# A change to a kernel

A Trainium2 kernel in Tile. Each change is traced through the code before it is run; then its result is given, and at the end why.

## The inputs

From the reference program:

~~~python
D_MODEL = 1024
BATCH = 1
SEQ = 512
DEPTH = 1
D_RNN = 1344
RNN_BLOCKS = 16
RNN_BLOCK_W = D_RNN // RNN_BLOCKS
RNN_CONV_W = 4
LRU_C = 8.0
N_HEADS = 16
N_KV = 4
HEAD_DIM = 64
GROUP = N_HEADS // N_KV
CMP_LEN = 32
CMP_STRIDE = 16
CMP_HIDDEN = 128
SEL_LEN = 64
N_SELECT = 16
WINDOW = 512
Q_BLOCK = 64
D_FF = 3 * D_MODEL
FFN_CONV_W = 3
EPS = 1e-6
NEG = -1e30
FORCE = 1e6
kernel_name = 'hybrid_rglru_nsa_convffn'
_drawn_inputs = setup_inputs
def setup_inputs(seed: int = 0) -> dict:
    key = jax.random.key(seed)
    k = jax.random.split(key, 28)
    def nrm(kk, shape, scale):
        return jax.random.normal(kk, shape, jnp.float32) * scale
    d, hd = D_MODEL, HEAD_DIM
    n_in = 2 * D_RNN + N_HEADS * hd + 6 * N_KV * hd + 3 * N_HEADS + 2 * d
    u = jax.random.uniform(k[9], (D_RNN,), jnp.float32, 0.9, 0.999)
    sg = u ** (1.0 / LRU_C)
    lam = jnp.log(sg) - jnp.log1p(-sg)
    return {
        'x': nrm(k[0], (BATCH, SEQ, d), 1.0),
        'norm1_g': 1.0 + nrm(k[1], (d,), 0.02),
        'w_in': nrm(k[2], (d, n_in), d ** -0.5),
        'rnn_conv_w': nrm(k[3], (RNN_CONV_W, D_RNN), RNN_CONV_W ** -0.5),
        'rnn_conv_b': nrm(k[4], (D_RNN,), 0.02),
        'rg_w_a': nrm(k[5], (RNN_BLOCKS, RNN_BLOCK_W, RNN_BLOCK_W), RNN_BLOCK_W ** -0.5),
        'rg_b_a': nrm(k[6], (D_RNN,), 0.02),
        'rg_w_x': nrm(k[7], (RNN_BLOCKS, RNN_BLOCK_W, RNN_BLOCK_W), RNN_BLOCK_W ** -0.5),
        'rg_b_x': nrm(k[8], (D_RNN,), 0.02),
        'lru_lambda': lam,
        'w_rnn_out': nrm(k[10], (D_RNN, d), D_RNN ** -0.5),
        'q_norm_g': 1.0 + nrm(k[11], (hd,), 0.02),
        'k_cmp_norm_g': 1.0 + nrm(k[12], (hd,), 0.02),
        'k_slc_norm_g': 1.0 + nrm(k[13], (hd,), 0.02),
        'k_win_norm_g': 1.0 + nrm(k[14], (hd,), 0.02),
        'cmp_pe_k': nrm(k[15], (CMP_LEN, hd), 0.1),
        'cmp_w1_k': nrm(k[16], (CMP_LEN * hd, CMP_HIDDEN), (CMP_LEN * hd) ** -0.5),
        'cmp_w2_k': nrm(k[17], (CMP_HIDDEN, hd), CMP_HIDDEN ** -0.5),
        'cmp_pe_v': nrm(k[18], (CMP_LEN, hd), 0.1),
        'cmp_w1_v': nrm(k[19], (CMP_LEN * hd, CMP_HIDDEN), (CMP_LEN * hd) ** -0.5),
        'cmp_w2_v': nrm(k[20], (CMP_HIDDEN, hd), CMP_HIDDEN ** -0.5),
        'w_attn_out': nrm(k[21], (N_HEADS * hd, d), (N_HEADS * hd) ** -0.5),
        'w_out': nrm(k[22], (d, d), d ** -0.5),
        'norm2_g': 1.0 + nrm(k[23], (d,), 0.02),
        'w_up': nrm(k[24], (d, 2 * D_FF), d ** -0.5),
        'ffn_conv_w': nrm(k[25], (FFN_CONV_W, 2 * D_FF), FFN_CONV_W ** -0.5),
        'ffn_conv_b': nrm(k[26], (2 * D_FF,), 0.02),
        'w_down': nrm(k[27], (D_FF, d), D_FF ** -0.5),
    }
def setup_inputs(seed=0):
    import zlib
    import numpy as np
    out = dict(_drawn_inputs(seed))
    spreads = {}
    factors = {'norm1_g': 6.662,
     'rg_b_a': 24.75,
     'rg_b_x': 8.0,
     'q_norm_g': 8.0,
     'k_cmp_norm_g': 50.155,
     'k_slc_norm_g': 8.0,
     'k_win_norm_g': 8.0,
     'cmp_pe_k': 8.0,
     'cmp_pe_v': 27.536,
     'norm2_g': 15.532,
     'ffn_conv_b': 15.375,
     'rnn_conv_b': 3.635}
    for name, (base, spread) in spreads.items():
        noise = np.random.default_rng([zlib.crc32(name.encode()), seed]).standard_normal(out[name].shape)
        drawn = base * np.exp(spread * noise) if base else spread * noise
        out[name] = jnp.asarray(drawn.astype(out[name].dtype))
    for name, factor in factors.items():
        out[name] = (out[name] * factor).astype(out[name].dtype)
    return out
~~~

## The kernel

This version passes the check below. Parts that the changes do not touch are left out, as marked.

~~~python
from contextlib import ExitStack, nullcontext
import numpy as np
import concourse.bass as bass
import concourse.tile as tile
from concourse import mybir
F32 = mybir.dt.float32
F32R = mybir.dt.float32r
I32 = mybir.dt.int32
AF = mybir.ActivationFunctionType
ALU = mybir.AluOpType
AX = mybir.AxisListType
PSUM = bass.MemoryType.PSUM
S = 512
D = 1024
D_RNN = 1344
D_FF = 3072
CH = 126
NCH = 11
NEG = -8e30
EPS = 1e-6
KO = D // 128
FC = D_FF // 128
P_G1, P_G2, P_KS, P_KW, P_KC, P_QG = 0, 8, 16, 17, 18, 19
P_CW, P_CB, P_BA, P_BX, P_LAM = 20, 64, 75, 86, 97
P_FW, P_FB = 108, 252
NP_ = 300
C_ID, C_ONE, C_MASK, C_CM, C_C01, C_BO, C_RM, C_HL = 0, 128, 256, 768, 896, 1024, 1026, 1030
NC_ = 1032
FILLS = [("q", 2), ("q", 3), ("qn", 1), ("k", 1), ("mga", 0), ("mga", 1), ("q", 4), ("q", 5), ("kf", 2), ("qn", 2),
         ("v", 1), ("mga", 2), ("q", 6), ("mga", 3), ("q", 7), ("qn", 3)]
FILLS += [("mga", 4), ("kf", 3)] + [("mga", c) for c in range(5, 8)] + [("mgr", c) for c in range(8)]
FILL_RATE = 1.8
PRO = 5
FILL_MORE = {(0, 0): 2, (0, 1): 1.5, (1, 5): 0.8, (4, 0): 0.8, (4, 1): 1.5, (4, 2): 1.2, (4, 3): 0.5, (7, 3): 1, (8, 0): 2, (12, 1): 2, (15, 1): 1}
FILL_CP = 1.2
LAG = 2
STEPS = (1, 1, 2, 2, 0, 0)
CMP_AT, CSTEP = 3, 4
MS_L0, MS_L, KL1, KL2, QN_L = 4, 3, 12, 14, 6
MS1, RT1, SQ_W = 3, 8, 4
VP0 = 4
HPRI = 200
DVE_LO = (("q", 0), ("w1v", 0))
NPL = 6
DLAST = 2
SUM_AT, SUM_RATE = 20, ((43, 1.0), (66, 2.4), (82, 16.0), (116, 2.0), (999, 3.0))
WLEAD = 2
EARLY = "mmSSSmmSSmmm"
RNN_STEPS = ("rx0 rx1 rx2 rx3 rg0 rx4 rx5 rg1 scan0 rgate0 rgate1 rg2 rgate2 rgate3 rx6 gelu0 rx7 rgate4 rgate5 rg3 "
             "scan1 rx8 rx9 rgate6 rx10 rgate7 gelu1 rgate8 rg4 rg5 scan2 rgate9 gelu2")
RNN_STEPS = [(s.rstrip("0123456789"), int(s.lstrip("abcdefghijklmnopqrstuvwxyz"))) for s in RNN_STEPS.split()]
MERGE = ("roa0 roa1 roa2 rob0 a0 a1 roa3 b0 b1 roa4 rob1 a2 b2 roa5 a3 b3 roa6 rob2 a4 b4 a5 b5 roa7 rob3 "
# ... lines 53 to 77 left out
PLAN = weight_plan()
WIDX = {(n, c): i for i, (n, c, _) in enumerate(PLAN)}
def drain(g):
    while True:
        try:
            next(g)
        except StopIteration as e:
            return e.value
def rows(c):
    return min(CH, D_RNN - CH * c)
class Kern:
    def __init__(self, tc, nc, a, out):
        self.tc, self.nc, self.a, self.out = tc, nc, a, out
        self.wpos = 0
        self.wpri = 0
        self.pool_lo = False
        self.wready = {}
        self.sum_steps = self.sums()
        self.sum_at = SUM_AT
        self.sum_done = NPL - 1
        self.rp2 = None
    def wtiles(self, rp=None, one=True):
        one = one and rp is not None
        raw = (rp or self.wp).tile([128, 1024], F32, name="wraw", bufs=1 if one else 2)
        hi = self.wp.tile([128, 1024], F32R, name="whi", bufs=3)
        lo = self.wp.tile([128, 1024], F32R, name="wlo", bufs=3)
        return raw, hi, lo
    def _wprep(self, i, rp=None, pri=None):
        nc = self.nc
        name, c, n = PLAN[i]
        more = self.rp2 if rp is None and i % 2 else None
        if name == "w2":
            raw = self.ea.tile([128, n], F32, name="w2r")
            hi, lo = (self.wp.tile([128, 1024], F32R, name=t, bufs=3) for t in ("whi", "wlo"))
        else:
            raw, hi, lo = self.wtiles(rp or more, more is None)
        w = self.a["w"][i, :, :n]
        if name in ("u1", "u2", "u3"):
            while self.sum_done < c:
                next(self.sum_steps)
            s = lambda n: self.ws[c][32 * n:32 * n + 32].rearrange("r (p x) -> (r p) x", p=4)
            q = {"u1": ((0, 512, w[:, 0:512]), (512, 1024, s(3))),
                 "u2": ((0, 512, s(0)), (512, 1024, s(1))),
                 "u3": ((0, 512, s(2)), (512, 1024, w[:, 512:1024]))}[name]
        else:
            q = ((0, n, w),)
        for o, e, src in q:
            dma = nc.sync.dma_start(raw[:, o:e], src)
        while self.sum_at <= i:
            with self.tc.issue_after(dma.ins):
                next(self.sum_steps, None)
            self.sum_at += next(r for n, r in SUM_RATE if self.sum_at < n)
        with self.tc.high_priority(self.wpri if pri is None else pri):
            self.last_hi = nc.scalar.copy(hi[:, :n], raw[:, :n])
            if self.pool_lo and (name, c) not in DVE_LO:
                for o in range(0, n, 256):
                    e = slice(o, min(o + 256, n))
                    nc.gpsimd.tensor_sub(lo[:, e], raw[:, e], hi[:, e].bitcast(F32))
            else:
                e = 512 if name == "rob" else n
                nc.vector.tensor_sub(lo[:, :e], raw[:, :e], hi[:, :e].bitcast(F32))
        if name == "rob":
            r = rows(NCH - 1)
            b = lambda x: x[:r, 512:].rearrange("p (m b c) -> p m b c", m=2, b=2)[:, :, 1]
            with self.tc.high_priority(HPRI):
                nc.vector.tensor_sub(b(hi), b(raw), b(hi).bitcast(F32))
        if name == "rg" and n == 1024:
            x = hi[:, 512:]
            with self.tc.high_priority(HPRI):
                nc.scalar.activation(x, x.bitcast(F32), AF.Copy, scale=self.cc[:, C_HL:C_HL + 1])
                nc.vector.scalar_tensor_tensor(x, lo[:, 512:].bitcast(F32), self.cc[:, C_HL + 1:C_HL + 2],
                                               x.bitcast(F32), ALU.mult, ALU.add)
        self.wready[(name, c)] = (hi, lo)
    def w(self, name, c, ahead=1):
        i = WIDX[(name, c)]
        while self.wpos <= min(i + ahead, len(PLAN) - 1):
            self._wprep(self.wpos)
            self.wpos += 1
        return self.wready.pop((name, c))
    def mm3(self, ps, wt, cols, rhs, first, last, rows=128):
        nc = self.nc
        wh, wl = (w[:rows, cols] for w in wt)
        xh, xl = (x[:rows] for x in rhs)
        nc.tensor.matmul(ps, wh, xh, start=first, stop=False)
        nc.tensor.matmul(ps, wh, xl, start=False, stop=False)
        nc.tensor.matmul(ps, wl, xh, start=False, stop=last)
    def proj_g(self, name, c):
        wt = self.w(name, c)
        ps = self.mmps()
        for k in range(KO):
            self.mm3(ps, wt, slice(128 * k, 128 * k + 128), (self.xh[:, k], self.xl[:, k]), k == 0, k == KO - 1)
            yield
        return ps
    def mmps(self):
        if self.early is None:
            return self.ps.tile([128, S], F32, name="mm", bufs=self.mmb)
        tag = EARLY[self.early]
        self.early += 1
        return self.ps.tile([128, S], F32, name="em", tag={"m": "mm", "S": "S"}[tag], bufs={"m": 2, "S": 3}[tag])
    def proj(self, name, c):
        return drain(self.proj_g(name, c))
    def split(self, hi, lo, src):
        self.nc.scalar.copy(hi, src)
        self.nc.vector.tensor_sub(lo, src, hi.bitcast(F32))
    def rsqrt(self, y, m, t):
        v = self.nc.vector
        v.tensor_scalar(y.bitcast(I32), m.bitcast(I32), -0.5, 1597463007.0, op0=ALU.mult, op1=ALU.add)
        v.tensor_mul(t, y, y)
        v.tensor_mul(t, t, m)
        v.scalar_tensor_tensor(t, t, -10.0 / 3, t, ALU.add, ALU.mult)
        v.scalar_tensor_tensor(y, t, 5.0, y, ALU.add, ALU.mult)
        v.tensor_mul(t, y, y)
        v.scalar_tensor_tensor(t, t, -0.5 * (3.0 / 8) ** 3, m, ALU.mult, ALU.mult)
        v.scalar_tensor_tensor(y, t, 1.5 * 3.0 / 8, y, ALU.add, ALU.mult)
    def norm_in(self, k, x, gcol):
        nc = self.nc
        g = self.pp[:, gcol + k:gcol + k + 1]
        nc.scalar.activation(self.xh[:, k], x, AF.Copy, scale=g)
        return nc.vector.scalar_tensor_tensor(self.xl[:, k], x, g, self.xh[:, k].bitcast(F32), ALU.mult, ALU.subtract)
    def norm_sq(self, k, x, pool):
        nc = self.nc
        if k == 0:
            self.sqa = pool.tile([128, S], F32, name="sqa")
            nc.scalar.activation(self.sqa, x, AF.Square)
        else:
            sq = pool.tile([128, S], F32, name="sq", bufs=2)
            nc.scalar.activation(sq, x, AF.Square)
            nc.gpsimd.tensor_tensor(self.sqa, self.sqa, sq, ALU.add)
    def build(self):
        tc, nc, a = self.tc, self.nc, self.a
        tp = lambda name, **kw: tc.tile_pool(name=name, bufs=1, reuse_waits="tile", **kw)
        L = ExitStack()
        with L:
            L.enter_context(tp("rpad", side="right")).tile([128, 56], F32, name="rpad")
# ... lines 212 to 214 left out
            drp = self.drp = L.enter_context(tc.tile_pool(name="drp", bufs=1, space=bass.MemoryType.DRAM))
            self.mg = {}
            for n in ("mga", "mgr"):
                for c in range(8):
                    self.mg[n, c] = drp.tile([128, S], F32, name=f"{n}{c}")
            self.pp = self.cst.tile([128, NP_], F32, name="pp")
            self.cc = self.cst.tile([128, NC_], F32, name="cc")
            self.ones = self.cst.tile([128, 128], F32R, name="ones")
            self.rstd = self.cst.tile([128, S], F32, name="rstd")
            self.rstdt = self.cst.tile([128, 4], F32, name="rstdt")
            nc.scalar.dma_start(self.pp, a["pp"])
            self.ident = self.cc[:, C_ID:C_ID + 128]
            self.xh = xp.tile([128, KO, S], F32R, name="xh")
            self.xl = xp.tile([128, KO, S], F32R, name="xl")
            R2 = ExitStack()
            with R2:
                with tp("at") as self.at, ExitStack() as at_ps, tc.manual_schedule(engines={mybir.EngineType.PE}):
# ... lines 232 to 234 left out
                    with tp("ea1", side="right") as self.ea:
                        pss = self.norm1()
                    with tp("ea2", side="right") as self.ea:
                        self.before_heads(pss)
                    self.early = None
                    otp = R2.enter_context(tp("otp", side="right"))
                    self.ot = otp.tile([128, KO, S], F32, name="ot")
# ... lines 242 to 251 left out
                self.ma = mgp.tile([128, KO, S], F32, name="ma")
                PB = ExitStack()
# ... lines 254 to 257 left out
            with tp("hgp", side="right") as self.hgp:
                self.hgh, self.hgl = {}, {}
                self.wpri = HPRI
                with tp("rnn") as self.rn:
                    self.rnn()
                self.wpri = 0
                with tp("mrg") as self.mr:
                    self.mh = self.mr.tile([128, KO, S], F32R, name="mh")
                    self.ml = self.mr.tile([128, KO, S], F32R, name="ml")
                    self.merge()
                    self.xn = mgp.tile([128, KO, S], F32, name="xn", tag="ma")
# ... lines 269 to 272 left out
    def run(self, g):
        while True:
            try:
                next(g)
            except StopIteration as e:
                return e.value
            self.tick()
    def norm1(self):
# ... lines 281 to 284 left out
        x = at.tile([128, KO, S], F32, name="x")
        msp = self.ps.tile([128, S], F32, name="msp", tag="O", bufs=1)
        warm = self.ea.tile([128, S], F32R, name="warm")
        nc.vector.memset(warm.bitcast(F32), 0.0)
        wt = [self.wtiles(), self.wtiles()]
        n = 256
        c = [slice(n * j, n * j + n) for j in range(4)]
        for j in range(4):
            for i in range(2):
                nc.sync.dma_start(wt[i][0][:, c[j]], a["w"][i, :, c[j]])
                nc.sync.dma_start(x[:, 2 * j + i], a["x"][:, 2 * j + i])
        for _ in range(10):
            nc.tensor.matmul(msp, warm[:, 0:128], warm, start=True, stop=True)
        nc.vector.memset(self.ones.bitcast(F32), 1.0)
        pss = [self.mmps() for _ in range(2)]
        for j in range(4):
            for i in range(2):
                k = 2 * j + i
                raw, hi, lo = wt[i]
                self.split(hi[:, c[j]], lo[:, c[j]], raw[:, c[j]])
                xl = self.norm_in(k, x[:, k], P_G1)
                if i == 1:
                    for kk in (k - 1, k):
                        for ps, w in zip(pss, wt):
                            self.mm3(ps, w[1:], slice(128 * kk, 128 * kk + 128), (self.xh[:, kk], self.xl[:, kk]),
                                     kk == 0, kk == KO - 1)
# ... lines 311 to 314 left out
        sqa = at.tile([128, S], F32, name="sqa")
        for k in range(KO):
            if k == SQ_W:
                self._wprep(3)
                self.wpos = 4
            sq = sqa if k == 0 else at.tile([128, S], F32, name="sq", bufs=3)
            with self.tc.issue_after(self.last_hi.ins):
                nc.scalar.activation(sq, x[:, k], AF.Square)
            if k:
                with self.tc.issue_after(xl.ins):
                    nc.vector.tensor_tensor(sqa, sqa, sq, ALU.add)
        self.rstd2t = self.cst.tile([128, 4], F32, name="rstd2t")
        e = at.tile([128, 4, 128], F32, name="rse")
        def token_rstd():
            ms = msp[:, 0:8].rearrange("p (t c) -> p t c", t=4)
            for t in range(4):
                nc.tensor.matmul(ms[:, t], sqa[:, 128 * t:128 * t + 128], self.cc[:, C_ONE:C_ONE + 2],
                                 start=True, stop=True)
            m = at.tile([128, 4], F32, name="rsm")
            w = at.tile([128, 4], F32, name="rsw")
            with self.tc.high_priority(HPRI):
                nc.vector.tensor_scalar(m, ms[:, :, 0], 1.0 / D, EPS, op0=ALU.mult, op1=ALU.add)
                self.rsqrt(self.rstdt, m, w)
                nc.scalar.copy(e, self.rstdt.rearrange("p (t o) -> p t o", o=1).to_broadcast([128, 4, 128]))
            nc.vector.scalar_tensor_tensor(self.rstd2t, self.rstdt, 1.0 / 64, self.rstdt, ALU.mult, ALU.mult)
        def row_rstd():
            pt = self.ps.tile([128, S], F32, name="T", bufs=2)
            for t in range(4):
                nc.tensor.transpose(pt[:, 128 * t:128 * t + 128], e[:, t], self.ident)
            with self.tc.high_priority(HPRI):
                nc.scalar.copy(self.rstd, pt)
        self.later(KO + MS1, token_rstd)
        self.later(KO + RT1, row_rstd)
        for c in range(2):
            pss.append(self.run(self.proj_g("vc", c)))
        return pss
    def before_heads(self, pss):
        nc, at = self.nc, self.at
        self.gkq = self.cst.tile([128, 3], F32, name="gkq")
        nc.vector.tensor_scalar(self.gkq, self.pp[:, P_KS:P_KS + 3], self.pp[:, P_QG:P_QG + 1], None, op0=ALU.mult)
        self.G = at.tile([128, 4, 48], F32, name="G")
        self.kfull, self.kraw, self.qs, self.rq, self.V, self.qms = {}, {}, {}, {}, {}, {}
        self.compress_in("k", pss[:2])
        self.compress_in("v", pss[2:])
# ... lines 359 to 362 left out
        for g in range(2):
            for x in range(2):
                self.later(1, lambda g=g, x=x: self.k_fin(g, x))
        self.run(self.compress_hid("v"))
        self.run(self.q_proj(1))
        self.later(4, lambda: self.q_norm(0))
        v = self.v_pair0()
        for _ in range(VP0):
# ... lines 371 to 373 left out
        self.run(v)
    def later(self, n, f, short=False):
        self.queue.append([n, f, short])
    def tick(self):
        for e in self.queue:
            e[0] -= 1
        self.due(0 if self.gather else len(self.queue))
    def due(self, n):
        while self.queue and self.queue[0][0] <= 0 and (n or not self.queue[0][2]):
            n -= self.queue[0][2]
            self.queue.pop(0)[1]()
    def short_ps(self, shape):
        tag, n = ("S", 3) if self.gather else ("T", 2)
        return self.ps.tile(shape, F32, name="sp", tag=tag, bufs=n)
    def heads(self):
# ... lines 389 to 391 left out
        def fill(n):
            due[0] += n
            while due[0] >= 1:
                due[0] -= 1
                next(fills, None)
                self.tick()
# ... lines 398 to 408 left out
        def mid():
            self.due(1)
            next(cs, None)
        for h in range(16):
            nx = self.scores(h + 1) if h < 15 else iter(())
            at = self.attend(h, cur, mid)
            for step, ns in enumerate(STEPS):
                if step == (CSTEP if h else CSTEP + 1) and h % 4 == 0:
                    self.cmp_probs(h // 4)
                    fill(FILL_CP)
                if step == CMP_AT and h % 4 == 3 and h < 15:
                    cs = self.cmp_scores(h // 4 + 1)
                next(at, None)
# ... lines 422 to 429 left out
    def fills(self):
        nc = self.nc
        for kind, c in FILLS:
            if kind == "q":
                yield from self.q_proj(c)
            elif kind == "qn":
                self.later(QN_L, lambda c=c: self.q_norm(c))
            elif kind == "k":
                yield from self.k_pair(c)
            elif kind == "kf":
                self.later(1, lambda c=c: self.k_fin(c, 0))
                self.later(4, lambda c=c: self.k_fin(c, 1))
            elif kind == "v":
                yield from self.v_pair(c)
            else:
                ps = yield from self.proj_g(kind, c)
                g = self.mgo.tile([128, S], F32, name="mgo", bufs=2)
                if kind == "mga":
                    nc.scalar.copy(g, ps)
                else:
                    nc.vector.tensor_mul(g, ps, self.rstd)
                nc.sync.dma_start(self.mg[kind, c], g)
    def compress_in(self, kind, pss):
        nc, at = self.nc, self.ea
        f = at.tile([128, 4, 8, 35], F32, name="cf", bufs=1)
        nc.sync.dma_start(f[:, :, :, 32:35], self.a["pe" + kind])
        for c in range(2):
            ps = pss[c]
            pv = ps.rearrange("p (q m s) -> p s m q", q=32, m=8, s=2)
            rv = self.rstd.rearrange("p (q m s) -> p s m q", q=32, m=8, s=2)
            for g in range(2):
                for par in range(2):
                    o = slice(64 * par, 64 * par + 64)
                    i = slice(64 * g, 64 * g + 64)
                    nc.vector.tensor_tensor(f[o, 2 * c + g, :, 0:32], pv[i, par], rv[i, par], ALU.mult)
        ch = at.tile([128, 2, 4, 8, 35], F32R, name="ch" + kind, tag="ch", bufs=2)
        flat = lambda t: t.rearrange("p g m q -> p (g m q)")
        setattr(self, "ch" + kind, ch)
        def rest():
            with nullcontext() if kind == "k" else self.tc.issue_after(self.last_sq.ins):
                nc.scalar.copy(flat(ch[:, 0]), flat(f))
            nc.vector.tensor_sub(flat(ch[:, 1]), flat(f), flat(ch[:, 0]).bitcast(F32))
        if kind == "k":
            rest()
        else:
            self.later(2 * KO + 1, rest)
    def compress_hid(self, kind):
        nc, at = self.nc, self.ea
        ch = getattr(self, "ch" + kind)
        ps = self.mmps()[:, 0:272].rearrange("p (s g i) -> p s g i", s=2, g=4)
        for m in range(16):
            if m % 8 == 0:
                wh, wl = self.w("w1" + kind, m // 8)
            col = slice(128 * (m % 8), 128 * (m % 8) + 128)
            q = m // 8
            nc.tensor.matmul(ps.rearrange("p s g i -> p (s g) i"), wh[:, col],
                             ch[:, :, :, m % 8, q:q + 34].rearrange("p s g i -> p (s g) i"),
                             start=(m == 0), stop=False)
            nc.tensor.matmul(ps[:, 0], wl[:, col], ch[:, 0, :, m % 8, q:q + 34],
                             start=False, stop=(m == 15))
            if m % 3 == 2:
                yield
        t = at.tile([128, 4, 34], F32, name="ct", bufs=2)
        nc.scalar.copy(t, ps[:, 1])
        nc.vector.tensor_add(t, t, ps[:, 0])
        b = at.tile([128, 1], F32, name="cb", bufs=2)
        nc.vector.tensor_copy(b, t[:, 0, 32:33])
        hid = at.tile([128, 4, 32], F32, name="hid" + kind)
        nc.scalar.activation(hid, t[:, :, 0:32], AF.Gelu_apprx_tanh, bias=b)
        if kind == "k":
            self.hk = at.tile([128, 2, 128], F32R, name="hk")
            self.split(self.hk[:, 0], self.hk[:, 1], hid.rearrange("p g i -> p (g i)"))
        else:
            self.hv = [at.tile([128, 4, 4, 32], F32R, name=n) for n in ("hv", "hvl")]
            h4 = hid.rearrange("p g (o i) -> p g o i", o=1).to_broadcast([128, 4, 4, 32])
            with self.tc.high_priority(HPRI):
                nc.scalar.copy(self.hv[0], h4)
                nc.vector.tensor_sub(self.hv[1], h4, self.hv[0].bitcast(F32))
    def compress_out(self):
# ... lines 509 to 511 left out
        ps = self.mmps()[:, 0:256].rearrange("p (g d) -> p g d", g=4)
# ... lines 513 to 518 left out
        self.vc2 = keep.tile([128, 2, 4, 64], F32R, name="vc2")
        self.split(self.vc2[:, 0], self.vc2[:, 1], ps)
        yield
        ps = self.mmps()[:, 0:128]
        self.mm3(ps, (w2h, w2l), slice(0, 128), (hk[:, 0], hk[:, 1]), True, True)
        kc = at.tile([128, 128], F32, name="kcn")
        k2 = at.tile([128, 128], F32, name="kc2")
        y = at.tile([128, 128], F32, name="kcy")
        t = at.tile([128, 128], F32, name="kct")
        nc.scalar.copy(kc, ps)
        nc.scalar.activation(k2, ps, AF.Square)
        self.kcs = keep.tile([128, 4, 2, 32], F32R, name="kcs")
        def rest():
            ms = self.ps.tile([128, 128], F32, name="T", bufs=2)
            nc.tensor.matmul(ms, self.cc[:, C_ONE:C_ONE + 128], k2, start=True, stop=True)
            nc.vector.tensor_scalar(k2, ms, 1.0 / 128, EPS, op0=ALU.mult, op1=ALU.add)
            self.rsqrt(y, k2, t)
            nc.vector.scalar_tensor_tensor(kc, kc, self.gkq[:, 2:3], y, ALU.mult, ALU.mult)
            kv = kc.rearrange("p (g i) -> p g i", g=4)
            self.split(self.kcs[:, :, 0], self.kcs[:, :, 1], kv)
        self.later(2, rest)
    def head_ms(self, ps, dst):
        nc, at = self.nc, self.at
        sq = at.tile([128, S], F32, name="hsq", tag="scr", bufs=2)
        with self.tc.high_priority(HPRI):
            self.last_sq = nc.scalar.activation(sq, ps, AF.Square)
        def rest():
            ms = self.short_ps([128, 4, 2])
            for t in range(4):
                nc.tensor.matmul(ms[:, t], sq[:, 128 * t:128 * t + 128], self.cc[:, C_BO:C_BO + 2], start=True, stop=True)
            nc.vector.tensor_copy(dst, ms)
        self.later(self.ms_l, rest, True)
    def head_rms(self, dst, msb, n, post):
        nc, at = self.nc, self.at
        bc = lambda t: t.rearrange("p (t o) -> p t o", o=1).to_broadcast([128, 4, n])
        y = at.tile([128, 4, n], F32, name="rmy", bufs=2)
        t = at.tile([128, 4, n], F32, name="rmt", bufs=2)
        nc.vector.tensor_tensor(msb, msb, bc(self.rstd2t), ALU.mult)
        nc.vector.tensor_scalar(msb, msb, EPS, None, op0=ALU.add)
        self.rsqrt(y, msb, t)
        nc.vector.scalar_tensor_tensor(dst, y, post, bc(self.rstdt), ALU.mult, ALU.mult)
    def k_pair(self, p):
        nc, at = self.nc, self.at
        raws = []
        msb = at.tile([128, 4, 4], F32, name="kms", bufs=2)
        for x, name in enumerate(("ks", "kw")):
            ps = yield from self.proj_g(name, p)
            raw = at.tile([128, S], F32, name="kraw", bufs=2)
            self.head_ms(ps, msb[:, :, 2 * x:2 * x + 2])
            nc.scalar.copy(raw, ps)
            raws.append(raw)
        rk = at.tile([128, 4, 4], F32, name="rk", bufs=2)
        def scale(x):
            pb = self.short_ps([128, S])
            for t in range(4):
                nc.tensor.transpose(pb[:, 128 * t:128 * t + 128], es[x][:, t].rearrange("p g o -> p (g o)"), self.ident)
            nc.vector.scalar_tensor_tensor(raws[x], raws[x], self.gkq[:, x:x + 1], pb, ALU.mult, ALU.mult)
        def chain():
            self.head_rms(rk, msb, 4, 1.0)
            expand(0)
        def expand(x):
            es[x] = at.tile([128, 4, 2, 64], F32, name="rke", tag="scr", bufs=2)
            for t in range(4):
                nc.scalar.copy(es[x][:, t], rk[:, t, 2 * x:2 * x + 2].rearrange("p (g o) -> p g o", o=1)
                                      .to_broadcast([128, 2, 64]))
        es = {}
        self.later(4, chain)
        self.later(KL1, lambda: scale(0), True)
        self.later(KL1, lambda: expand(1))
        self.later(KL2, lambda: scale(1), True)
        self.kraw[p] = raws
    def k_fin(self, g, x):
        nc, at = self.nc, self.at
        if x == 0:
            self.kfull[g] = tuple(at.tile([128, 2, S], F32R, name=n, bufs=2) for n in ("kh", "kl"))
# ... lines 594 to 596 left out
        o = slice(64 - i.start, 128 - i.start)
        with self.tc.issue_after(self.last_exp.ins) if g == 3 else nullcontext():
            nc.scalar.copy(kh[i, x], raw[i])
            nc.vector.tensor_sub(kl[i, x], raw[i], kh[i, x].bitcast(F32))
            nc.scalar.copy(kh[o, x], kh[i, x].bitcast(F32))
            nc.vector.tensor_copy(kl[o, x], kl[i, x].bitcast(F32))
    def q_proj(self, c):
        nc, at = self.nc, self.at
        ps = yield from self.proj_g("q", c)
        if c % 2 == 0:
            self.qms[c // 2] = at.tile([128, 4, 4], F32, name="qms", bufs=2)
        self.head_ms(ps, self.qms[c // 2][:, :, 2 * (c % 2):2 * (c % 2) + 2])
        for g in range(2):
            q = at.tile([128, S], F32R, name="qs", bufs=8)
            i = slice(64 * g, 64 * g + 64)
            o = slice(64 - 64 * g, 128 - 64 * g)
            nc.scalar.copy(q[i], ps[i])
            nc.vector.tensor_sub(q[o], ps[i], q[i].bitcast(F32))
            self.qs[2 * c + g] = q
    def q_norm(self, g):
        rq = self.at.tile([128, 4, 4], F32, name="rq", bufs=2)
        self.head_rms(rq, self.qms[g], 4, 0.125)
        self.rq[g] = rq
    def v_pair0(self):
        nc, at = self.nc, self.at
        n, kk = 304, 3
        pss = [self.ps.tile([128, n], F32, name="v0", tag=t, bufs=b) for t, b in (("S", 3), ("S", 3), ("O", 1), ("S", 3))]
        for k in range(KO):
            if k % kk == 0:
                wh, wl = self.w("v0", k // kk)
            col = slice(n * (k % kk), n * (k % kk) + n)
            for ts in ((range(4),) if k % kk == 0 else (range(2), range(2, 4))):
                for x, w in ((self.xh, wh), (self.xl, wh), (self.xh, wl)):
                    for t in ts:
                        nc.tensor.matmul(pss[t], x[:, k, 128 * t:128 * t + 128], w[:, col], start=(k == 0 and x is self.xh and w is wh),
                                         stop=(k == KO - 1 and w is wl))
                yield
                if len(ts) == 4:
                    yield
        for t in range(4):
            nc.scalar.activation(self.G[:, t], pss[t][:, 256:304], AF.Copy, scale=self.rstdt[:, t:t + 1])
            self.v_split(0, t, pss[t])
        nc.scalar.activation(self.G, self.G, AF.Exp, scale=-1.0)
        nc.vector.tensor_scalar(self.G, self.G, 1.0, None, op0=ALU.add)
        nc.vector.reciprocal(self.G, self.G)
        gc = self.G.rearrange("p t (h x) -> p x t h", x=3)[:, 0]
        any_block = self.cc[:, C_C01:C_C01 + 128].rearrange("p (t i) -> p t i", t=4)[:, :, 0:1]
        nc.vector.tensor_tensor(gc, gc, any_block.to_broadcast([128, 4, 16]), ALU.mult)
    def v_split(self, p, t, ps):
        nc = self.nc
        rs = self.rstdt[:, t:t + 1]
        v = self.at.tile([128, 4, 128], F32R, name="v", bufs=8)
        pv = ps[:, 0:256].rearrange("p (a d) -> p a d", a=4)
        nc.scalar.activation(v[:, :, 0:64], pv, AF.Copy, scale=rs)
        nc.vector.scalar_tensor_tensor(v[:, :, 64:128], pv, rs, v[:, :, 0:64].bitcast(F32), ALU.mult, ALU.subtract)
        self.V[(p, t)] = v
    def v_pair(self, p):
        nc, at = self.nc, self.at
        n, kk = 256, 4
        ws = [self.w(f"v{p}", j, ahead=0) for j in range(2)]
        for t in range(4):
            ps = self.ps.tile([128, n], F32, name="mm", bufs=self.mmb)
            for k in range(KO):
                wh, wl = ws[k // kk]
                col = slice(n * (k % kk), n * (k % kk) + n)
                tok = slice(128 * t, 128 * t + 128)
# ... lines 663 to 668 left out
    def cmp_scores(self, g):
        nc, at = self.nc, self.at
        s = self.hd.tile([128, 4, 4, 32], F32, name="cs", bufs=1)
        lo = self.hd.tile([128, 4, 4, 32], F32, name="cl", bufs=1)
        for r2 in range(2):
            ps = self.ps.tile([128, 2, 4, 64], F32, name="S", bufs=3)
# ... lines 675 to 686 left out
        m = self.hd.tile([128, 16], F32, name="cmx", bufs=2)
        nc.vector.tensor_reduce(m, s3, axis=AX.X, op=ALU.max)
        b16 = lambda t: t.rearrange("p (a o) -> p a o", o=1).to_broadcast([128, 16, 32])
        rqt = self.hd.tile([128, 4, 4], F32, name="rqt", bufs=2)
# ... lines 691 to 694 left out
        sm = self.hd.tile([128, 16], F32, name="csm", bufs=2)
# ... lines 696 to 700 left out
        p = self.hd.tile([128, 4, 4, 32], F32, name="cl", bufs=1)
# ... lines 702 to 704 left out
    def cmp_probs(self, g):
        nc, at = self.nc, self.at
        p = self.cp
        T = self.ps.tile([128, S], F32, name="T", bufs=2)
        for t in range(4):
            nc.tensor.transpose(T[:, 128 * t:128 * t + 128], p[:, t].rearrange("p r i -> p (r i)"), self.ident)
        self.pc = [self.hd.tile([128, S], F32R, name=f"cp{r}", bufs=1) for r in range(2)]
# ... lines 712 to 717 left out
        self.vcp = self.hd.tile([128, 2, 128], F32R, name="vcp", bufs=1)
# ... lines 719 to 721 left out
    def scores(self, h):
# ... lines 723 to 728 left out
        mx = self.hd.tile([128, 2, 4], F32, name="mx", bufs=2)
        sm = self.hd.tile([128, 2, 4], F32, name="sm", bufs=2)
        bs = self.hd.tile([128, 2, 4], F32, name="bs", bufs=2)
        s = {}
        for i, xs in ((0, (0, 1)), (1, (0, 1)), (2, (0,)), (3, (0,)), (2, (1,)), (3, (1,))):
# ... lines 734 to 736 left out
            ps = self.ps.tile([128, len(xs), n], F32, name="S", bufs=3)
            nc.tensor.matmul(ps, qt, kh[:, xs[0]:xs[-1] + 1, 0:n], start=True, stop=False)
            nc.tensor.matmul(ps, qt, kl[:, xs[0]:xs[-1] + 1, 0:n], start=False, stop=True)
            for x in xs:
                s[i, x] = self.hd.tile([128, n], F32, name=f"s{i}", bufs=4)
# ... lines 742 to 756 left out
    def attend(self, h, s, mid):
        nc, at = self.nc, self.at
        g, p = h // 4, h // 8
        if h == 0:
            self.hd.tile([128, 48], F32, name="hpad")
        O = self.ps.tile([128, S], F32, name="O", bufs=1)
        first = [True]
        def pv(lhsT, rhs, q0, last=False):
            for n, r in enumerate(rhs):
                nc.tensor.matmul(O[:, q0:S], lhsT, r, start=first[0], stop=(last and n == len(rhs) - 1))
                first[0] = False
        pend = []
        for bank in ([(0, 0)], [(0, 1), (0, 3)], [(1, 1), (1, 3)], [(1, 0)], [(0, 2), (1, 2)]):
            T = self.ps.tile([128, S], F32, name="T", bufs=2)
# ... lines 771 to 775 left out
            th = self.hd.tile([128, S], F32R, name="pth", bufs=5)
            tl = self.hd.tile([128, S], F32R, name="ptl", bufs=5)
# ... lines 778 to 799 left out
        t = at.tile([128, S], F32, name="olo", tag="scr", bufs=2)
        nc.scalar.copy(t[0:64], O[64:128])
        nc.vector.tensor_tensor(self.ot[o, h // 2], O[0:64], t[0:64], ALU.add)
    def out_split(self, otl):
        self.oh = otl.tile([128, KO, S], F32R, name="oh")
        self.ol = otl.tile([128, KO, S], F32R, name="ol")
        for k in range(KO):
            self.split(self.oh[:, k], self.ol[:, k], self.ot[:, k])
    def renorm(self, k):
        nc = self.nc
        x = self.xr.tile([128, S], F32, name="xr", bufs=2)
        nc.sync.dma_start(x, self.a["x"][:, k])
        nc.vector.tensor_mul(x, x, self.rstd)
        self.norm_in(k, x, P_G1)
    def attn_out(self):
# ... lines 815 to 820 left out
        for m in range(8):
            wt = self.w("ao", m)
            ps = self.ps.tile([128, S], F32, name="mm", bufs=self.mmb)
# ... lines 824 to 829 left out
            if m == 3:
                with self.tc.issue_after(ins):
                    self.c8 = self.lru_c8()
                    self.npw = self.cst.tile([128, 3 * FC + 8], F32, name="npw")
# ... lines 834 to 837 left out
    def tab(self, *args, **kw):
        with self.tc.issue_after(self.last_tab.ins):
            self.last_tab = self.nc.scalar.activation(*args, **kw)
    def lru_exp(self):
        lam = self.pp[:, P_LAM:P_LAM + NCH]
        self.lt = self.cst.tile([128, NCH], F32, name="lt")
        self.ly = self.cst.tile([128, NCH], F32, name="ly")
        self.nc.vector.tensor_scalar(self.lt, lam, -1.0, None, op0=ALU.mult)
        self.nc.vector.tensor_tensor(self.lt, self.lt, lam, ALU.max)
        self.tab(self.ly, self.lt, AF.Exp, scale=-1.0)
    def lru_c8(self):
        nc = self.nc
        lam = self.pp[:, P_LAM:P_LAM + NCH]
        c8 = self.cst.tile([128, NCH], F32, name="c8")
        t, y = self.lt, self.ly
        s = self.cst.tile([128, NCH], F32, name="ls")
# ... lines 854 to 867 left out
    def rnn(self):
# ... lines 869 to 872 left out
        gs = {NCH - 1: self.hgp.tile([128, S], F32, name="g", tag=f"l{NCH - 1}")}
        def rx(c):
            ps = self.proj("rx", c)
            u = rn.tile([128, S + 32], F32, name="u", bufs=2)[:, 0:S + 3]
# ... lines 877 to 880 left out
            xc = rn.tile([128, S], F32, name="xc", bufs=6)
# ... lines 882 to 884 left out
            xch = rn.tile([128, S], F32R, name="xch", bufs=5)
            xcl = rn.tile([128, S], F32R, name="xcl", bufs=5)
            self.split(xch, xcl, xc)
            if (c ^ 1) < NCH:
                st[c ^ 1] = rn.tile([128, S], F32R, name="st", bufs=4)
# ... lines 890 to 893 left out
        def gates(t, xs):
# ... lines 895 to 898 left out
            for o in range(n)[::-1]:
                for gi in range(2):
                    pss[o, gi] = self.ps.tile([128, S], F32, name="mm", bufs=self.mmb)
                    b = gi * n + o
                    self.mm3(pss[o, gi], wt, slice(128 * b, 128 * b + 128), xs[o][1:], True, n == 1, rows(2 * t + o))
            for o in range(n)[::-1]:
# ... lines 905 to 910 left out
                r = rn.tile([128, S], F32, name="r", bufs=6)
                iv = self.hgp.tile([128, S], F32, name="iv", tag=f"h{c}")
# ... lines 913 to 917 left out
        def scan(batch):
            av = {}
            for c, r, iv in batch:
                av[c] = rn.tile([128, S], F32, name="a", bufs=4)
                self.tab(av[c], r, AF.Exp, scale=c8[:, c:c + 1])
                self.tab(r, r, AF.Tanh, scale=c8[:, c:c + 1])
                tm = rn.tile([128, S], F32, name="tm", bufs=2)
# ... lines 925 to 931 left out
        def rgate(c):
            ps = self.proj("rgate", c)
            gs[c] = self.hgp.tile([128, S], F32, name="g", tag=f"l{c}")
            if c < 8:
                self.last_g = nc.scalar.copy(gs[c], ps)
            else:
                with self.tc.high_priority(HPRI):
                    self.last_g = nc.vector.tensor_copy(gs[c], ps)
            o = 64 + 2 * c
            nc.gpsimd.dma_start(gs[NCH - 1][o:o + 2], gs[c][126:])
        def gelu(cs):
            for c in cs:
                n = rows(c)
                self.tab(gs[c][:n], gs[c][:n], AF.Gelu_apprx_tanh)
                hg = rn.tile([128, S], F32, name="hg", bufs=2)
                nc.vector.tensor_mul(hg[:n], gs[c][:n], hc[c][:n])
                self.hgh[c] = self.hgp.tile([128, S], F32R, name="hgh", tag=f"h{c}")
                self.hgl[c] = self.hgp.tile([128, S], F32R, name="hgl", tag=f"l{c}")
                self.split(self.hgh[c][:n], self.hgl[c][:n], hg[:n])
                if c == NCH - 1:
                    self.hgb = self.hgp.tile([128, S], F32R, name="hgb")
# ... lines 953 to 968 left out
    def merge(self):
        nc, mr = self.nc, self.mr
        sg, ps = {}, {}
        def part(m, w, cs):
            for i, c in enumerate(cs):
                self.mm3(ps[m], w, slice(128 * i, 128 * i + 128), (self.hgh[c], self.hgl[c]), c == 0, False, CH)
        def early(m):
            sg[m] = mr.tile([128, S], F32, name="sg", bufs=5)
            nc.sync.dma_start(sg[m], self.mg["mgr", m])
            w = self.w("roa", m)
            self.tab(sg[m], sg[m], AF.Sigmoid)
            ps[m] = self.ps.tile([128, S], F32, name="mm", bufs=self.mmb)
            part(m, w, range(8))
# ... lines 982 to 999 left out
    def w_out(self):
        nc, mr = self.nc, self.mr
        for m in range(8):
            wt = self.w("wo", m)
            ps = self.ps.tile([128, S], F32, name="mm", bufs=self.mmb)
            for k in range(KO):
                self.mm3(ps, wt, slice(128 * k, 128 * k + 128), (self.mh[:, k], self.ml[:, k]), k == 0, k == KO - 1)
            xr = mr.tile([128, S], F32, name="xr", bufs=2)
# ... lines 1008 to 1016 left out
        ps = [self.proj("up", 0)]
        ms = self.ps.tile([128, S], F32, name="misc")[:, 0:8].rearrange("p (t c) -> p t c", t=4)
# ... lines 1019 to 1021 left out
        small = lambda n: mr.tile([128, 4], F32, name=n)
        m, y, w = small("rsm"), small("rsy"), small("rsw")
        e = mr.tile([128, 4, 128], F32, name="rse")
# ... lines 1025 to 1029 left out
        with self.tc.high_priority(HPRI):
            pt = self.ps.tile([128, S], F32, name="mm", bufs=self.mmb)
# ... lines 1032 to 1036 left out
    def sums(self):
        nc, a = self.nc, self.a
        self.ws = {}
        def first(j, h):
            if h == 0:
                self.ws[j] = self.drp.tile([128, 2048], F32, name=f"ws{j}")
            o = slice(64 * h, 64 * h + 64)
            nc.sync.dma_start(self.ws[j][o], a["wi"][j, o])
        def add(j, o, src):
            nc.gpsimd.dma_start(self.ws[j][o], src, accum_op=ALU.add, max_dma_last_dim=8192)
# ... lines 1047 to 1060 left out
    def ffn(self):
# ... lines 1062 to 1064 left out
        f = [ff.tile([128, 8, S], F32, name="f0")]
        fs = lambda j: f[j // 8][:, j % 8]
        npw = self.npw
        def conv(src, c, neg=False):
            tap = lambda j: npw[:, j * FC + c - FC:j * FC + c - FC + 1] if neg else pc(P_FW, j * nu + c)
            y = ff.tile([128, S], F32, name="y", bufs=4)
            nc.scalar.activation(y, src, AF.Identity, bias=pc(P_FB, c), scale=tap(2))
            for j in (1, 0):
                n = 2 - j
                nc.vector.scalar_tensor_tensor(y[:, n:], src[:, 0:S - n], tap(j), y[:, n:], ALU.mult, ALU.add)
            return y
        def plain(c):
            ps = self.up0.pop(0) if self.up0 else self.proj("up", c)
            nc.vector.tensor_mul(ps, ps, self.rstd)
            return conv(ps, c)
        def gated(j, yg, yv):
            nc.gpsimd.tensor_mul(fs(j), yg, yv)
        SB = {}
        ff.tile([128, 8], F32, name="opad")
        def op(name, src):
            SB[name] = [ff.tile([128, 4, 256], F32R, name=name + h) for h in ("h", "l")]
            self.split(*SB[name], src)
        def prep(x, tmp):
# ... lines 1088 to 1093 left out
            t = lambda: tmp.tile([128, 4, 256], F32, name="t", bufs=3)
# ... lines 1095 to 1115 left out
        def prod(ps, w, o, name, start=False):
            for k in range(4):
                c = slice(o + 128 * k, o + 128 * k + 128)
                xh, xl = (x[:, k] for x in SB[name])
                nc.tensor.matmul(ps, w[0][:, c], xh, start=start and k == 0, stop=False, skip_group_check=True)
                nc.tensor.matmul(ps, w[0][:, c], xl, start=False, stop=False, skip_group_check=True)
                nc.tensor.matmul(ps, w[1][:, c], xh, start=False, stop=(k == 3), skip_group_check=True)
        def seed(j):
            r0 = self.ps.tile([128, S], F32, name="mm", bufs=self.mmb)
            r1 = self.ps.tile([128, S], F32, name="mm", bufs=self.mmb)
# ... lines 1126 to 1132 left out
            with self.tc.high_priority(HPRI):
                ad = ff.tile([128, S], F32, name="ad", bufs=2)
                ac = ff.tile([128, 256], F32, name="ac", bufs=2)
# ... lines 1136 to 1141 left out
        def rest(j, r0, r1):
            w = self.w("u3", j, WLEAD)
            prod(r0[:, 256:512], w, 0, "b22")
            prod(r0[:, 0:256], w, 512, "b21")
            w = self.w("u4", j, WLEAD)
            prod(r1[:, 0:256], w, 0, "t4")
            yg = conv(r0, j)
            nc.scalar.activation(yg, yg, AF.Gelu_apprx_tanh)
            gated(j, yg, conv(r1, FC + j, True))
        with self.tc.tile_pool(name="xt", bufs=1, reuse_waits="tile") as xt:
            x = xt.tile([128, KO, S], F32, name="xs")
# ... lines 1153 to 1161 left out
        f += [self.xp.tile([128, 8, S], F32, name="f" + t, tag=t) for t in ("xh", "xl")]
        ff.tile([128, 56], F32, name="fpad")
        with self.tc.tile_pool(name="fd", bufs=1, reuse_waits="tile") as fd:
# ... lines 1165 to 1171 left out
    def down(self, fd, fs):
        nc = self.nc
        ps = [self.ps.tile([128, S], F32, name="mm", bufs=self.mmb) for _ in range(7)]
        ps.append(self.ps.tile([128, S], F32, name="misc"))
        ops = {}
        def get(k):
            w = self.w("dn", k, 2 if k < 2 else 1)
            h, l = (fd.tile([128, S], F32R, name=n, bufs=4) for n in ("fh", "fl"))
            nc.scalar.copy(h, fs(k))
            with self.tc.issue_after(self.last_sum.ins):
                nc.vector.tensor_sub(l, fs(k), h.bitcast(F32))
            ops[k] = (w, (h, l))
        def mm(m, k, c=slice(0, S)):
            w, x = ops[k]
            self.mm3(ps[m][:, c], w, slice(128 * m, 128 * m + 128), [t[:, c] for t in x], k == 0, k == FC - 1 and c.stop == S)
        get(0)
        get(1)
        for ms in (range(0, 4), range(4, 8)):
# ... lines 1190 to 1198 left out
        for m in range(8):
            o = self.ff.tile([128, S], F32, name="y", bufs=4)
# ... lines 1201 to 1207 left out
def lay_out(i):
# ... lines 1209 to 1216 left out
    def kmaj(w):
        return w.reshape(-1, 128, w.shape[1]).transpose(1, 0, 2)
# ... lines 1219 to 1222 left out
    def gate_block(w, co, ci):
        z = np.zeros((128, 128), f)
        for n in range(16):
            a0, a1 = max(84 * n, chans[ci].start), min(84 * n + 84, chans[ci].stop)
            b0, b1 = max(84 * n, chans[co].start), min(84 * n + 84, chans[co].stop)
            if a0 < a1 and b0 < b1:
                z[a0 - chans[ci].start:a1 - chans[ci].start, b0 - chans[co].start:b1 - chans[co].start] = \
                    w[n, a0 - 84 * n:a1 - 84 * n, b0 - 84 * n:b1 - 84 * n]
        return z
    def up(c):
        return kmaj(np.asarray(i["w_up"])[:, 128 * c:128 * c + 128])
    W = np.zeros((len(PLAN), 128, 1024), f)
# ... lines 1235 to 1300 left out
    for col, n in ((P_KS, "k_slc_norm_g"), (P_KW, "k_win_norm_g"), (P_KC, "k_cmp_norm_g"), (P_QG, "q_norm_g")):
        pp[:, col] = np.tile(np.asarray(i[n]), 2)
# ... lines 1303 to 1329 left out
    def pe_pad(pe):
        p = np.asarray(pe).reshape(2, 8, 2, 64).transpose(2, 3, 1, 0).reshape(128, 1, 8, 2)
        z = np.zeros((128, 4, 8, 3), f)
        z[..., :2] = p
        return z
# ... lines 1335 to 1338 left out
def kernel(**inputs):
# ... lines 1340 to 1343 left out
    aps = {k: nc.dram_tensor("in_" + k, v.shape, mybir.dt.from_np(v.dtype), kind="ExternalInput").ap()
           for k, v in arrays.items()}
    out = nc.dram_tensor("out_0", (128, KO, S), F32, kind="ExternalOutput").ap()
# ... lines 1347 to 1352 left out
~~~

## The check

Each version is built for the chip and then run in the instruction-level simulator with its race detector on. The run must end, and the outputs must be finite and agree with the reference within bounds. A version can fail by a data race, a semaphore race, a deadlock, NaN or inf, wrong values, a read of memory that it has not written, or a refusal by the build. The simulator fills memory that was never written with NaN and refuses most reads of bytes that still belong to an earlier tile. Tile gives a tile its slot at its first write; tiles of one tag take their slots in the order in which the code first writes them, while other ready work may be reordered; a deadlock over slots is found when the kernel is built. The race detector takes semaphore waits and drains, with what follows from them, as order. Queue order serves between TensorE's matmuls and transposes, except in the row-tile case below; on another engine it does not order a compute instruction's write after an earlier compute instruction's read, whatever the distance. It also counts as data races, when nothing orders them, two engines on one PSUM bank and 32-partition quadrant, reads included; two matmuls from different row tiles of one tiling mode into one bank and quadrant; and two Pool instructions in which different Q7 cores both read or both write the same 16 partitions, the cores being counted from each operand's start partition. A wait on an engine's compute instruction covers its earlier compute instructions. Most reads of SBUF or PSUM bytes last written under another tensor's name are refused, padding included.

## Change 1, to the kernel above

~~~diff
--- before.py
+++ after.py
@@ -37,7 +37,7 @@
 STEPS = (1, 1, 2, 2, 0, 0)
 CMP_AT, CSTEP = 3, 4
 MS_L0, MS_L, KL1, KL2, QN_L = 4, 3, 12, 14, 6
-MS1, RT1, SQ_W = 3, 8, 4
+MS1, RT1, SQ_W = 3, 9, 4
 VP0 = 4
 HPRI = 200
 DVE_LO = (("q", 0), ("w1v", 0))
@@ -305,9 +305,11 @@
                 xl = self.norm_in(k, x[:, k], P_G1)
                 if i == 1:
                     for kk in (k - 1, k):
-                        for ps, w in zip(pss, wt):
-                            self.mm3(ps, w[1:], slice(128 * kk, 128 * kk + 128), (self.xh[:, kk], self.xl[:, kk]),
-                                     kk == 0, kk == KO - 1)
+                        o = slice(128 * kk, 128 * kk + 128)
+                        for n, (x2, y) in enumerate(((1, self.xh), (1, self.xl), (2, self.xh))):
+                            for ps, w in zip(pss, wt):
+                                nc.tensor.matmul(ps, w[x2][:, o], y[:, kk], start=(kk + n == 0),
+                                                 stop=(kk == KO - 1 and n == 2))
                 if k == KO - 1:
                     self._wprep(2, self.ea, 20)
                     nc.sync.dma_start(self.cc, a["cc"])
@@ -354,8 +356,8 @@
         nc.vector.tensor_scalar(self.gkq, self.pp[:, P_KS:P_KS + 3], self.pp[:, P_QG:P_QG + 1], None, op0=ALU.mult)
         self.G = at.tile([128, 4, 48], F32, name="G")
         self.kfull, self.kraw, self.qs, self.rq, self.V, self.qms = {}, {}, {}, {}, {}, {}
-        self.compress_in("k", pss[:2])
-        self.compress_in("v", pss[2:])
+        self.later(1, lambda: self.compress_in("k", pss[:2]))
+        self.later(1, lambda: self.compress_in("v", pss[2:]))
         self.run(self.k_pair(0))
         self.pool_lo = True
         self.run(self.compress_hid("k"))
@@ -495,7 +497,8 @@
         b = at.tile([128, 1], F32, name="cb", bufs=2)
         nc.vector.tensor_copy(b, t[:, 0, 32:33])
         hid = at.tile([128, 4, 32], F32, name="hid" + kind)
-        nc.scalar.activation(hid, t[:, :, 0:32], AF.Gelu_apprx_tanh, bias=b)
+        with self.tc.issue_after(self.last_rke.ins) if kind == "k" else nullcontext():
+            nc.scalar.activation(hid, t[:, :, 0:32], AF.Gelu_apprx_tanh, bias=b)
         if kind == "k":
             self.hk = at.tile([128, 2, 128], F32R, name="hk")
             self.split(self.hk[:, 0], self.hk[:, 1], hid.rearrange("p g i -> p (g i)"))
@@ -546,7 +549,8 @@
             ms = self.short_ps([128, 4, 2])
             for t in range(4):
                 nc.tensor.matmul(ms[:, t], sq[:, 128 * t:128 * t + 128], self.cc[:, C_BO:C_BO + 2], start=True, stop=True)
-            nc.vector.tensor_copy(dst, ms)
+            with self.tc.high_priority(HPRI):
+                nc.vector.tensor_copy(dst, ms)
         self.later(self.ms_l, rest, True)
     def head_rms(self, dst, msb, n, post):
         nc, at = self.nc, self.at
@@ -578,9 +582,8 @@
             expand(0)
         def expand(x):
             es[x] = at.tile([128, 4, 2, 64], F32, name="rke", tag="scr", bufs=2)
-            for t in range(4):
-                nc.scalar.copy(es[x][:, t], rk[:, t, 2 * x:2 * x + 2].rearrange("p (g o) -> p g o", o=1)
-                                      .to_broadcast([128, 2, 64]))
+            self.last_rke = nc.scalar.copy(es[x], rk[:, :, 2 * x:2 * x + 2].rearrange("p t (g o) -> p t g o", o=1)
+                                           .to_broadcast([128, 4, 2, 64]))
         es = {}
         self.later(4, chain)
         self.later(KL1, lambda: scale(0), True)
~~~

### Trace

1. The hunks in order.
- a. `RT1` 8 to 9: `row_rstd` (writer of `self.rstd`, PSUM tag "T") is queued with count 17 instead of 16.
- b. `norm1`: the matmuls into `pss[0]` and `pss[1]` are interleaved, with new start and stop expressions.
- c. `before_heads`: both `compress_in` calls become queue entries with count 1 (tiles cf, ch; readers of `pss[0..3]` and `self.rstd`).
- d. `compress_hid("k")`: the Gelu is issued after `self.last_rke`.
- e. `head_ms.rest`: priority on the copy out of `ms`.
- f. `expand`: four ScalarE copies into `es[x]` become one, kept as `last_rke`.

2. Hunk b, operands. `wt[i]` is `(raw, hi, lo)`, so `w[1]` is hi and `w[2]` is lo. The triples give hi·xh, hi·xl, lo·xh, the three products of `mm3`. `start=(kk + n == 0)` holds only at kk=0, n=0, once for each `ps`; at kk=3 neither flag is set; `stop` falls at kk=7, n=2. The Trainium skill (PSUM) warns that when two groups open in one bank and quadrant both use start, the second start clears the first group's bits. Each `ps` is [128, 512] fp32, 2 KiB, a full bank, and the two are live tiles in the two slots of "mm". The groups are in separate banks. At j=1, kk=2,3 need columns 256:512, split for both `i` before the `i == 1` branch. Closed.

3. Hunk a, queue count. `later(11, token_rstd)` and `later(17, row_rstd)` are queued; `run(proj_g("vc", c))` ticks 8 times each, 16 in all. `token_rstd` fires at tick 11. `row_rstd` fired at tick 16 before; now it leaves `norm1` with count 1. Is `self.rstd` read before it is written? The printed reader nearest is `compress_in`, which hunk c defers.

4. Hunk c, order. The queue on entry to `k_pair(0)` is [row_rstd 1, ci_k 1, ci_v 1]. Ticks are now numbered from the start of `k_pair(0)`. At tick 1 all counts reach 0 and `due` pops from the front: `row_rstd`, then ci_k, then ci_v. `rstd` is written before `rv` is read. If `gather` is set, `n` is 0, but `not self.queue[0][2]` still lets non-short entries pass. `row_rstd` uses `e` from pool ea1, which is closed by the `with` before tick 1: in `norm1` the name `at` is set on lines left out (281 to 284).

5. Which pool holds `e`? `x = at.tile(...)` and `warm = self.ea.tile(...)` use different names, and `sqa`, `e` come from `at`. The other methods bind `at` to `self.at` or `self.ea`, both. The binding is left out. If `at` is ea1, the transposes would read `e` after its pool closed. The two spellings in one method suggest differing pools only weakly, and the verdict cannot rest on this line. It stays an open risk.

6. PSUM slots under `EARLY = "mmSSSmmSSmmm"`. Indices 0,1 (mm) are `pss[0:2]`; 2,3 (S) are the vc projections; 4 (S) is ks; 5 (mm) is kw. The ks group now starts before `compress_in` is traced. It takes the third "S" slot (bufs 3), free, so its first three matmuls wait on no release. The transposes of `row_rstd` follow them on TensorE, using "T". kw needs an mm slot at tick 9; `pss[0]` is released by ci_k's `tensor_tensor` reads, traced at tick 1, depending on the transposes issued earlier. No cycle. `self.early` order is unchanged since `compress_in` calls no `mmps`.

7. Deferred `rest` for "v". `later(2*KO+1, rest)` = 17 was queued before tick 1 and due at tick 17; it is now queued during tick 1, after the decrement, so due at tick 18. Tick 8 queues `head_ms` rest (ks) behind it; since only the front is popped, it waits for rest_v. After tick 16 `k_pair` queues hms(kw) with `ms_l`, chain 4, scale0 12, expand1 12, scale1 14.

8. `compress_hid("k")` yields at m = 2, 5, 8, 11, 14: ticks 17 to 21. `self.chk` was set at tick 1. Tick 18: rest_v, then hms(ks). With `ms_l` 4 (`MS_L0`), hms(kw) and chain are due at tick 20; with 3, hms(kw) at 19. Short entries under `gather` would be held; `self.early` mode and the setting of `gather` are left out. With `gather` clear, `n = len(queue)` admits them. chain runs `expand(0)` at tick 20, so `last_rke` exists before the Gelu traced after tick 21. `last_sq` at rest_v is kw's Square, as before. `chv` is written at tick 18, ahead of `compress_hid("v")`.

9. Tile cf, bufs=1. f_k is read by rest_k at tick 1, f_v is first written by its DMA after that release, then read at tick 18. Same sequence as before, one tick later. Sync queue: `self.w("ks", 0)` now issues weight loads before the pe DMAs. The splits of those weights take whi/wlo slots whose release depends on vc matmuls already traced, not on `compress_in`; `ea` is ea2 at tick 1, as intended. The f_v DMA precedes the later weight loads and waits on rest_k, which needs only `rstd` and `pss`. Closed.

10. Tag "scr", bufs=2. Write order: sq(ks) tick 8, sq(kw) tick 16, es[0] tick 20. sq(ks) is released by hms(ks) matmuls traced at tick 18, before es[0]'s write. The slot comes free without depending on anything later.

11. Hunk d. The edge puts the Gelu behind es[0]'s copy on ScalarE. That copy depends on `rk`, on `msb`, on the hms matmuls, traced among compress_hid's matmuls and earlier than m=15. Nothing upstream of the copy needs `hid`. No cycle. The data waits for `t` and `b` stay with Tile.

12. Hunk f. Output `es[x]` is [128, 4, 2, 64], contiguous, all 512 columns written. Input `rk[:, :, 2x:2x+2]` has steps 4, 1, 0 over counts 4, 2, 64: three free dims, fp32, SBUF. The Trainium skill (SBUF) gives an operand the ISA's 4-D tensor layout; `nc.scalar.copy(self.hv[0], h4)` has a broadcast of equal rank. For x=1 the columns 2:4 lie inside the row of 16. Element (t, g, o) gets `rk[t, 2x+g]`, equal to the removed loop. The removed copies carried only Tile's own dependencies, which the single copy inherits: `scale` reads `es[x][:, t]` after it.

13. Hunk e changes priority alone. The copy still waits for the four matmuls into `ms`, and `dst` slices are written before `head_rms` reads `msb`, in the queue order of step 8.

14. No fault follows from the printed lines. The riskiest new access is `compress_in` reading `self.rstd`, whose writer now falls outside `norm1`; it is closed by `self.queue.pop(0)[1]()`, which runs `row_rstd` first at tick 1. Next come the pool of `e` (step 5) and the presence of `last_rke` (step 8), both resting on lines left out. The forecast is a pass.

Verdict before the run: it passes the check (chance of passing: 85 in 100).

### Result

The version passed the check. It also gave the right result on a Trainium2 chip.

## Why change 1 passed

A near version read memory that it had not written, or went out of bounds:

~~~text
RuntimeError: Attempt to read data for sbuf tensor rstd_89 (id: 9) accessed memory that's uninitialized
~~~

From that version to this one:

~~~diff
--- before.py
+++ after.py
@@ -357,6 +357,6 @@
         self.G = at.tile([128, 4, 48], F32, name="G")
         self.kfull, self.kraw, self.qs, self.rq, self.V, self.qms = {}, {}, {}, {}, {}, {}
-        self.compress_in("k", pss[:2])
-        self.compress_in("v", pss[2:])
+        self.later(1, lambda: self.compress_in("k", pss[:2]))
+        self.later(1, lambda: self.compress_in("v", pss[2:]))
         self.run(self.k_pair(0))
         self.pool_lo = True
~~~

The danger lay in `RT1` going from 8 to 9. `norm1` queues `row_rstd`, the printed writer of `self.rstd`, with count `KO + RT1` = 17, and then ticks 16 times, 8 for each `proj_g("vc", c)`. It therefore returns with `row_rstd` still queued at count 1, where the passing kernel's count of 16 fired it on the last tick. The deciding rule comes from the code: queued functions are traced in queue order, and Tile derives dependencies from that traced order, so a read traced before the write waits on nothing.

The two `self.later(1, lambda: self.compress_in(...))` lines keep it right. They sit behind `row_rstd`, and at the first tick of `k_pair(0)` `self.queue.pop(0)[1]()` runs `row_rstd` first, then both calls. `nc.scalar.copy(self.rstd, pt)` is thus traced before `rv` is read.

The near version called `compress_in` directly, before the first tick of `k_pair(0)`, with `row_rstd` still queued. The message names `rstd_89` as read uninitialized; the reader is not named, but the only read of `self.rstd` in the calls that the diff moves is `tensor_tensor(f[o, 2 * c + g, :, 0:32], pv[i, par], rv[i, par], ALU.mult)`. On a chip that read would take stale SBUF bytes (not run).

The trace in hindsight. Steps 3 and 4 decided it: 17 against 16 ticks, then the pop order `row_rstd`, ci_k, ci_v. Two statements went too far without changing the outcome: step 4 gives as fact that `e` comes from pool ea1, which the printed lines do not show, and step 9 says rest_k needs only `rstd` and `pss`, although it also reads the columns of `f` written by the earlier pe DMA. Step 5 rested on the left-out binding of `at` in `norm1`; the pass settles that `e` was still readable when the transposes ran in `k_pair(0)`. Step 8 rested on left-out values of `ms_l` and `gather`; the successful build settles that `last_rke` existed before the Gelu was traced. Steps 6 and 9 on slot cycles are confirmed by the build.

To carry over. When a change raises the delay of a queued writer in a trace-time tick queue, count the ticks against the new delay, and check that every reader of its tile is traced after it, in queue order.
